# A change to a kernel

A Trainium2 kernel in Tile for eight cores. Each change is traced through the code before it is run; then its result is given, and at the end why.

## The inputs

From the reference program:

~~~python
D_MODEL = 1024
BATCH = 1
SEQ = 512
DEPTH = 2
D_MIX = D_MODEL
HEAD_DIM = 64
H_FOX = 6
FOX_W = H_FOX * HEAD_DIM
CONV_GROUPS = 4
CONV_W = CONV_GROUPS * HEAD_DIM
CONV_K = 3
H_MLA = 6
Q_LORA = 256
KV_LORA = 256
QK_NOPE = 64
QK_ROPE = 32
V_DIM = 64
MLA_W = H_MLA * V_DIM
N_OUT_HEADS = D_MIX // HEAD_DIM
IN_W = 3 * FOX_W + H_FOX + 3 * CONV_W + Q_LORA + KV_LORA + QK_ROPE
ROPE_THETA = 10000.0
Q_BLOCK = 128
D_FF = 2816
N_EXPERTS = 8
TOP_K = 2
D_EXPERT = 3584
MOE_BLOCK = 128
N_DENSE = (DEPTH + 1) // 2
N_MOE = DEPTH // 2
ALPHA = (2 * DEPTH) ** 0.25
BETA = (8 * DEPTH) ** -0.25
LN_EPS = 1e-5
RMS_EPS = 1e-6
kernel_name = 'hybrid_fox_conv_mla_deepnorm_moe'
_drawn_inputs = setup_float32
def setup_float32(seed: int = 0) -> dict:
    key = jax.random.key(0)
    ks = jax.random.split(key, 24)
    def nrm(k, shape, scale):
        return jax.random.normal(k, shape, jnp.float32) * scale
    return {
        'x': nrm(ks[0], (BATCH, SEQ, D_MODEL), 1.0),
        'c': nrm(ks[1], (BATCH, D_MODEL), 1.0),
        'w_mod': nrm(ks[2], (DEPTH, D_MODEL, 6 * D_MODEL), 0.3 * D_MODEL ** -0.5),
        'b_mod': nrm(ks[3], (DEPTH, 6 * D_MODEL), 0.02),
        'w_in': nrm(ks[4], (DEPTH, D_MODEL, IN_W), D_MODEL ** -0.5),
        'b_fgate': jnp.linspace(1.0, 5.0, H_FOX, dtype=jnp.float32)[None, :] + nrm(ks[5], (DEPTH, H_FOX), 0.1),
        'w_conv': nrm(ks[6], (DEPTH, CONV_K, CONV_W), CONV_K ** -0.5),
        'q_norm_g': 1.0 + nrm(ks[7], (DEPTH, Q_LORA), 0.02),
        'kv_norm_g': 1.0 + nrm(ks[8], (DEPTH, KV_LORA), 0.02),
        'w_uq': nrm(ks[9], (DEPTH, Q_LORA, H_MLA * (QK_NOPE + QK_ROPE)), Q_LORA ** -0.5),
        'w_ukv': nrm(ks[10], (DEPTH, KV_LORA, H_MLA * (QK_NOPE + V_DIM)), KV_LORA ** -0.5),
        'head_norm_g': 1.0 + nrm(ks[11], (DEPTH, D_MIX), 0.02),
        'w_o': nrm(ks[12], (DEPTH, D_MIX, D_MODEL), BETA * D_MIX ** -0.5),
        'ln1_g': 1.0 + nrm(ks[13], (DEPTH, D_MODEL), 0.02),
        'ln1_b': nrm(ks[14], (DEPTH, D_MODEL), 0.02),
        'ln2_g': 1.0 + nrm(ks[15], (DEPTH, D_MODEL), 0.02),
        'ln2_b': nrm(ks[16], (DEPTH, D_MODEL), 0.02),
        'ffn_w_gate': nrm(ks[17], (N_DENSE, D_MODEL, D_FF), D_MODEL ** -0.5),
        'ffn_w_up': nrm(ks[18], (N_DENSE, D_MODEL, D_FF), D_MODEL ** -0.5),
        'ffn_w_down': nrm(ks[19], (N_DENSE, D_FF, D_MODEL), BETA * D_FF ** -0.5),
        'router_w': nrm(ks[20], (N_MOE, D_MODEL, N_EXPERTS), D_MODEL ** -0.5),
        'exp_w_gate': nrm(ks[21], (N_MOE, N_EXPERTS, D_MODEL, D_EXPERT), D_MODEL ** -0.5),
        'exp_w_up': nrm(ks[22], (N_MOE, N_EXPERTS, D_MODEL, D_EXPERT), D_MODEL ** -0.5),
        'exp_w_down': nrm(ks[23], (N_MOE, N_EXPERTS, D_EXPERT, D_MODEL), BETA * D_EXPERT ** -0.5),
    }
def setup_float32(seed=0):
    import zlib
    import numpy as np
    out = dict(_drawn_inputs(seed))
    spreads = {}
    factors = {'q_norm_g': 8.0, 'kv_norm_g': 5.372, 'head_norm_g': 4.138}
    for name, (base, spread) in spreads.items():
        noise = np.random.default_rng([zlib.crc32(name.encode()), seed]).standard_normal(out[name].shape)
        drawn = base * np.exp(spread * noise) if base else spread * noise
        out[name] = jnp.asarray(drawn.astype(out[name].dtype))
    for name, factor in factors.items():
        out[name] = (out[name] * factor).astype(out[name].dtype)
    return out
def setup_inputs():
    return {k: jnp.asarray(v).astype(jnp.bfloat16) for k, v in setup_float32(0).items()}
~~~

## The kernel

This version passes the check below. Parts that the changes do not touch are left out, as marked.

~~~python
import numpy as np
from concourse import mybir
from concourse.dve_ops import TENSOR_MUL_SAT
import concourse.bass as bass
F32 = mybir.dt.float32
F16 = mybir.dt.float16
BF16 = mybir.dt.bfloat16
I32 = mybir.dt.int32
U32 = mybir.dt.uint32
ACT = mybir.ActivationFunctionType
ALU = mybir.AluOpType
AX = mybir.AxisListType
# ... lines 13 to 15 left out
def input_shard_spec():
    return {
        "x": (None, CORES, None),
        "w_mod": (None, None, CORES),
        "ffn_w_gate": (None, None, CORES),
        "ffn_w_up": (None, None, CORES),
        "ffn_w_down": (None, CORES, None),
        "exp_w_gate": (None, None, None, CORES),
        "exp_w_up": (None, None, None, CORES),
        "exp_w_down": (None, None, CORES, None),
# ... lines 26 to 34 stand in the diff
    base[64:128, 192:256] = 1.0 / 64
    for p in range(3):
        for a in range(2):
            for j in range(3):
                base[32 * j + 2 * p + a, 256 + p * 128 + a * 64:256 + p * 128 + (a + 1) * 64] = 1.0
    mask = np.zeros((8, 128, 512), np.float32)
    for r in range(8):
        q = r * 64 + np.arange(64)
        m = np.where(np.arange(512)[None, :] <= q[:, None], 0.0, -1e30)
        mask[r, 0:64] = m
        mask[r, 64:128] = m
    inv = 10000.0 ** (-np.arange(0, 32, 2, dtype=np.float32) / np.float32(32))
    ang = np.arange(512, dtype=np.float32)[None, :] * inv[:, None].astype(np.float32)
    cos, sin = np.cos(ang), np.sin(ang)
    rope = np.zeros((8, 32, 2, 64), np.float32)
    for r in range(8):
        s = slice(r * 64, r * 64 + 64)
        rope[r, 0:16, 0] = cos[:, s]
        rope[r, 16:32, 0] = cos[:, s]
        rope[r, 0:16, 1] = sin[:, s]
        rope[r, 16:32, 1] = sin[:, s]
    sio = np.zeros((8, 64, 128), np.float32) + 128 * np.arange(8)[:, None, None] + np.arange(128)
    return base, mask.astype(np.float32), rope.astype(np.float32), sio.astype(np.float32)
def kernel(tc, ins, outs):
    nc = tc.nc
    pid = nc.partition_id()
    base_np, mask_np, rope_np, sio_np = _tables()
    t_base = nc.inline_tensor(base_np, name="tbase")
    t_mask = nc.inline_tensor(mask_np, name="tmask")
    t_rope = nc.inline_tensor(rope_np, name="trope")
    t_sio = nc.inline_tensor(sio_np, name="tsio")
    from contextlib import ExitStack
    with ExitStack() as st:
# ... lines 68 to 73 stand in the diff
        sp = st1.enter_context(tc.sbuf_pool(name="small", bufs=1))
        sp2 = st1.enter_context(tc.sbuf_pool(name="small2", bufs=2))
        def big():
            return eb.tile([128, 11264], BF16, name="eb", tag="eb")
        def ps(shape, dt=F32):
            return pp.tile(shape, dt, tag="ps", name="ps")
        mm = nc.tensor.matmul
        SYNC = mybir.DependencyInfo(mybir.DependencyClass.Sync, mybir.DependencyReason.DATA)
        def load(out, in_, after=None):
            d = nc.sync.dma_start(out=out, in_=in_)
            if after is not None:
                tc.add_manual_dep(d.ins, after.ins.name, SYNC, reason="load window")
            return d
        def act_table(name):
            tc.keep_in_program_order(nc.scalar.preload_act_table_set(name))
        V = nc.vector
# ... lines 90 to 175 stand in the diff
        V.memset(onesb[:], 1.0 / 1024)
        ones256 = cp.tile([128, 128], BF16, name="ones256")
        V.memset(ones256[:], 1.0 / 256)
        eps_ln = cp.tile([128, 1], F32, name="eps_ln")
        V.memset(eps_ln[:], 1e-5)
        eps_rms = cp.tile([128, 1], F32, name="eps_rms")
        V.memset(eps_rms[:], 1e-6)
        bfg32 = cp.tile([6, 2], F32, name="bfg32")
        V.tensor_copy(bfg32[:], bfg[:])
        pA = ps([128, 104], BF16)
        nc.tensor.transpose(pA[:], vecA[:], idb[0:104, 0:104])
        vA = cp.tile([128, 104], F32, name="vA")
        V.tensor_copy(vA[:], pA[:])
        pB = ps([128, 100], BF16)
        nc.tensor.transpose(pB[:], vecB[:], idb[0:100, 0:100])
        vB = cp.tile([128, 100], F32, name="vB")
        V.tensor_copy(vB[:], pB[:])
        vG = cp.tile([128, 64], F32, name="vG")
        V.tensor_scalar(vG[:], vB[:, 0:64], ALPHA, None, op0=ALU.mult)
        def avec(n, l):
            return vG[:, VB[n] + l * 8:VB[n] + (l + 1) * 8]
        def vec(n, l, cnt):
            return vB[:, VB[n] + l * cnt:VB[n] + (l + 1) * cnt]
        pX = ps([128, 8, 64], BF16)
        for k in range(8):
            nc.tensor.transpose(pX[:, k, :], x_tok[:, k * 128:(k + 1) * 128], idb[0:64, 0:64])
# ... lines 202 to 204 left out
        nc.gpsimd.tensor_scalar(xA[:], xT[:], ALPHA, None, op0=ALU.mult)
        ce = cp.tile([128, 8], F32, name="ce")
        S.activation(ce[:], vA[:, 96:104], ACT.Exp, scale=-1.0)
        V.tensor_scalar(ce[:], ce[:], 1.0, None, op0=ALU.add)
        V.reciprocal(ce[:], ce[:])
        V.tensor_tensor(ce[:], ce[:], vA[:, 96:104], op=ALU.mult)
        chl = cp.tile([128, 8, 2], BF16, name="chl")
# ... lines 212 to 218 stand in the diff
                    mm(pM[:, j, :], lhsT=wm[l][:, k, j * 128:(j + 1) * 128], rhs=chl[:, k, :],
                       start=(k == 0), stop=(k == 7))
            mine = cp.tile([128, 6], F32, name=f"modmine{l}")
            V.tensor_reduce(mine[:], pM[:], axis=AX.X, op=ALU.add)
            every = cp.tile([128, 8, 6], F32, name=f"modall{l}")
            with tc.collective(replica_groups=GROUPS, shared_outs=[every[:]], sems=1) as cc:
                inc = cc.remote_dma_broadcast_einops(every[:], mine[:], remote_sem=cc.sems[0], repeat="R p f -> S p R f")
                cc.wait_inc(cc.sems[0], inc, acquire=[every[:]])
            mod = cp.tile([128, 48], F32, name=f"mod{l}")
            V.tensor_tensor(mod[:], every[:].rearrange("p r f -> p (r f)"), vA[:, l * 48:(l + 1) * 48], op=ALU.add)
# ... lines 229 to 234 stand in the diff
            return v.unsqueeze(2).to_broadcast([v.shape[0], v.shape[1], n])
        def combine(g, b, scale, shift, name):
            A = cp.tile([128, 8], F32, name=name + "A")
            B = cp.tile([128, 8], F32, name=name + "B")
            V.tensor_tensor(A[:], g, scale, op=ALU.mult)
            V.tensor_tensor(B[:], b, scale, op=ALU.mult)
            V.tensor_tensor(B[:], B[:], shift, op=ALU.add)
            return A[:], B[:]
        def affine(n, A, B):
            h32 = sp.tile([128, 8, 64], F32, name="h32", tag="G")
            hi = sp2.tile([128, 8, 64], F16, name="h_hi")
            for k in range(8):
                V.tensor_scalar(h32[:, k, :], n[:, k, :], A[:, k:k + 1], B[:, k:k + 1], op0=ALU.mult, op1=ALU.add)
                if k % 4 == 3:
                    S.copy(hi[:, k - 3:k + 1, :], h32[:, k - 3:k + 1, :])
            return h32, hi
        def layer_norm(ys, gate, ax):
            r = sp.tile([128, 8, 64], F32, name="ln_r", tag="Fc")
            r16 = sp.tile([128, 8, 64], F16, name="ln_r16")
            sq = sp.tile([128, 8, 64], BF16, name="ln_sq")
            for k in range(8):
                V.scalar_tensor_tensor(out=r[:, k, :], in0=ys(k), scalar=gate[:, k:k + 1], in1=ax[:, k, :],
                                       op0=ALU.mult, op1=ALU.add)
# ... lines 258 to 261 left out
            for i, src in enumerate((r16, sq)):
                for k in range(8):
                    mm(pm[:, i, :], lhsT=onesb[:], rhs=src[:, k, :], start=(k == 0), stop=(k == 7))
            st_ = sp.tile([128, 4, 64], F32, name="ln_st")
            V.tensor_copy(st_[:, 0, :], pm[:, 0, :])
            V.tensor_tensor(st_[:, 1, :], st_[:, 0, :], st_[:, 0, :], op=ALU.mult)
# ... lines 268 to 271 left out
            for h in range(2):
                V.tensor_tensor(r[:, 4 * h:4 * h + 4], r[:, 4 * h:4 * h + 4], bcm(st_[:, 2, :], 4), op=ALU.mult)
            return r
        def bcm(v, n=8):
            return v.unsqueeze(1).to_broadcast([128, n, 64])
        def residual(n, g, b, pool=None):
            x = (pool or sp2).tile([128, 8, 64], F32, name="xT")
# ... lines 279 to 294 stand in the diff
                nc.gpsimd.tensor_copy(wq[:, k, :, 112:128], uq[:, k, :, 64:80])
            def proj(out, c0, m, lo=False, wt=None):
                n = 16 if lo else 8
                i = 0
                for src in ((hhi, hlo) if lo else (hhi,)):
                    for k in range(8):
                        lw = win[:, k, c0:c0 + m] if wt is None else wt[:, k, c0:c0 + m]
                        mm(out, lhsT=lw, rhs=src[:, k, :], start=(i == 0), stop=(i == n - 1))
# ... lines 303 to 313 left out
            for g in range(2):
                for t in range(2):
                    mm(pS[:, g, :], lhsT=ones256[:], rhs=lsq[:, g * 2 + t, :], start=(t == 0), stop=(t == 1))
# ... lines 317 to 332 left out
            for t in range(4):
                gcol = vec("q_norm_g" if t < 2 else "kv_norm_g", l, 2)[:, t % 2:t % 2 + 1]
                V.scalar_tensor_tensor(out=lat[:, t, :], in0=lat[:, t, :], scalar=gcol, in1=lrs[:, t // 2, :],
                                       op0=ALU.mult, op1=ALU.mult)
# ... lines 337 to 341 left out
            V.tensor_tensor(u[:, :, 2:66], cg[:], pU[:, 4:6, :], op=ALU.mult)
# ... lines 343 to 349 left out
            V.scalar_tensor_tensor(out=fa[:], in0=fx[:], scalar=-1.0, in1=fx[:], op0=ALU.mult, op1=ALU.max)
# ... lines 351 to 353 left out
            lf = sp.tile([6, 64], F32, name="lf")
            V.tensor_tensor(lf[:], fx[:], fa[:], op=ALU.subtract)
            kf = sp.tile([128, 3, 64], F16, name="kf")
            S.copy(kf[:], pK[:])
# ... lines 358 to 364 stand in the diff
                    for k in range(2):
                        mm(pKM[:, h, :], lhsT=ukv[:, k, h, 0:64], rhs=src[:, 2 + k, :], start=(i == 0), stop=(i == 3))
                        i += 1
            pVM = ps([64, 6, 64])
            i = 0
            for src in (lhi, llo):
                for k in range(2):
                    mm(pVM[:], lhsT=src[:, 2 + k, :], rhs=ukv[:, k, :, 64:128], start=(i == 0), stop=(i == 3))
                    i += 1
            km = sp.tile([96, 6, 64], F16, name="km")
# ... lines 375 to 378 left out
            V.tensor_tensor(kr1[64:96], pR[64:96, :], rope[64:96, 0, :], op=ALU.mult)
            V.tensor_tensor(kr2[64:96], pR[96:128, :], rope[64:96, 1, :], op=ALU.mult)
            V.tensor_tensor(km[64:96], kr1[64:96].unsqueeze(1).to_broadcast([32, 6, 64]),
                            kr2[64:96].unsqueeze(1).to_broadcast([32, 6, 64]), op=ALU.add)
            kfa = ap.tile([128, 8, 3, 64], F16, name="kfa")
            kma = ap.tile([96, 8, 6, 64], F16, name="kma")
            vas = [ap.tile([128, 8, 384], F16, name=f"vsa{g}", tag=f"vsa{g}") for g in range(2)]
            lfa = ap.tile([6, 8, 64], F32, name="lfa", tag="xtok")
            hla = ap.tile([128, 8, 4], F32, name="hla")
            shared = [lfa[:], hla[:], kfa[:], vas[0][0:64], kma[:], vas[1][0:64]]
# ... lines 389 to 405 left out
            for h in range(6):
                i = 0
                for src in (lhi, llo):
                    for k in range(2):
                        mm(pQM[:, h, :], lhsT=wq[:, k, h, :], rhs=src[:, k, :], start=(i == 0), stop=(i == 3))
                        i += 1
            qm = sp.tile([96, 6, 64], F16, name="qm")
# ... lines 413 to 415 left out
            V.tensor_tensor(qr1[64:96], pQM[64:96], rope[64:96, 0, :].unsqueeze(1).to_broadcast([32, 6, 64]), op=ALU.mult)
            V.tensor_tensor(qr2[64:96], pQM[96:128], rope[64:96, 1, :].unsqueeze(1).to_broadcast([32, 6, 64]), op=ALU.mult)
# ... lines 418 to 420 left out
            if l == 0:
                V.memset(ones6[:], 1.0)
                mixer.ones6 = ones6
                fst = ap.tile([96, 512], BF16, name="fst")
                V.memset(fst[:], 0.0)
                mixer.fst = fst
            fst = mixer.fst
            V.tensor_tensor_scan(out=Fc[:], data0=mixer.ones6[:], data1=lfa[:].rearrange("p r f -> p (r f)"), initial=0.0,
                                 op0=ALU.mult, op1=ALU.add)
            G = sp.tile([6, 512], F32, name="G", tag="G")
            V.tensor_scalar(G[:], Fc[:], -8.0, None, op0=ALU.mult)
            V.tensor_copy(fst[0:6, :], G[:])
            V.tensor_tensor(G[:], G[:], fst[0:6, :], op=ALU.subtract)
            V.tensor_copy(fst[32:38, :], G[:])
# ... lines 435 to 446 stand in the diff
                    for a in range(2):
                        o_ = pS_[a * 64:(a + 1) * 64]
                        if grp == 0:
                            mm(o_, lhsT=qf[a * 64:(a + 1) * 64, p, :], rhs=kfa[a * 64:(a + 1) * 64, :, p, :],
                               start=True, stop=False, skip_group_check=True)
                        else:
                            mm(o_, lhsT=qm[:, 2 * p + a, :], rhs=kma[:, :, 2 * p + a, :], start=True, stop=True)
                    if grp == 0:
                        mm(pS_[:], lhsT=sel[:, p, :], rhs=fst[:], start=False, stop=True, skip_group_check=True)
                    sm = sp2.tile([128, 512], F32, name="sm", tag="sm")
                    mx = sp2.tile([128, 1], F32, name="mx")
                    V.tensor_tensor_reduce(out=sm[:], in0=pS_[:].rearrange("p r f -> p (r f)"), in1=mask[:], op0=ALU.add,
                                           op1=ALU.min, scale=-sc, scalar=3.0e38, accum_out=mx[:])
                    pr = sp2.tile([128, 512], F16, name="pr")
# ... lines 461 to 463 left out
                    dg = sp2.tile([128, 128], F16, name="dg")
                    V.tensor_scalar(dg[:], id16[:], den[:, 1:2], None, op0=ALU.mult)
                    pT = ps([128, 4, 128])
                    for b in range(4):
                        mm(pT[:, b, :], lhsT=pr[:, b * 128:(b + 1) * 128], rhs=dg[:], start=True, stop=True)
                    pt = sp2.tile([128, 4, 128], F16, name="pt")
# ... lines 470 to 479 left out
            V.tensor_copy(u[:, :, 0:2], hz[:, bass.ds(pid, 1), :].rearrange("p o (t j) -> p (o t) j", t=2))
            cw = vec("w_conv", l, 6)
            for t in range(2):
                cv = sp2.tile([128, 64], F32, name="cv")
                V.tensor_scalar(cv[:], u[:, t, 0:64], cw[:, t:t + 1], None, op0=ALU.mult)
                V.scalar_tensor_tensor(out=cv[:], in0=u[:, t, 1:65], scalar=cw[:, 2 + t:3 + t], in1=cv[:], op0=ALU.mult, op1=ALU.add)
                V.scalar_tensor_tensor(out=cv[:], in0=u[:, t, 2:66], scalar=cw[:, 4 + t:5 + t], in1=cv[:], op0=ALU.mult, op1=ALU.add)
                V.tensor_tensor(oT[:, 3 + t, :], cv[:], bg[:, t, :], op=ALU.mult)
# ... lines 488 to 490 left out
            mm(pN[:], lhsT=blk[:], rhs=osq[:], start=True, stop=True)
# ... lines 492 to 494 left out
            V.tensor_tensor(ors[:], ors[:], bc(vec("head_norm_g", l, 8)), op=ALU.mult)
            on = sp.tile([128, 8, 64], F16, name="on")
            V.tensor_tensor(on[:], oT[:], ors[:], op=ALU.mult)
            pYs = []
            for m in range(8):
# ... lines 500 to 506 stand in the diff
        ones16 = cp.tile([128, 64], F16, name="ones16")
        V.memset(ones16[:], 1.0)
        def exchange_h(hhi, extra=None):
            ha = ap.tile([128, 8, 8, 64], F16, name="ha", tag="ha")
            outs_ = [ha[:]]
            if extra is not None:
                outs_.append(extra[0][:])
            with tc.collective(replica_groups=GROUPS, shared_outs=outs_, sems=1) as cc:
                tot = cc.remote_dma_broadcast_einops(ha[:].rearrange("p r k f -> p r (k f)"), hhi[:].rearrange("p k f -> p (k f)"),
                                                     remote_sem=cc.sems[0], repeat="R p f -> S p R f")
                if extra is not None:
                    tot += cc.remote_dma_broadcast_einops(extra[0][:].rearrange("p r k f -> p r (k f)"),
                                                          extra[1][:].rearrange("p k f -> p (k f)"),
                                                          remote_sem=cc.sems[0], repeat="R p f -> S p R f")
                cc.wait_inc(cc.sems[0], tot, acquire=outs_)
            return ha
        def reduce_scatter(send):
            recv = ap.tile([128, 8, 512], F16, name="recv", tag="ha")
            with tc.collective(replica_groups=GROUPS, shared_outs=[recv[:]], sems=1) as cc:
                inc = cc.remote_dma_broadcast_einops(recv[:], send[:], remote_sem=cc.sems[0], rearrange="R p S f -> S p R f")
                cc.wait_inc(cc.sems[0], inc, acquire=[recv[:]])
            pYs = []
# ... lines 529 to 535 stand in the diff
            t = sp.tile([128, 3, 512], F16, name="t_ff")
            for j, width in enumerate((128, 128, 96)):
                pg = ps([128, 8, 64])
# ... lines 539 to 559 stand in the diff
        act_table("natural_log_exp_and_others")
        send = ap.tile([128, 8, 8, 64], F16, name="send", tag="vsa0")
        for m in range(8):
            pd = ps([128, 8, 64])
            for j, width in enumerate((128, 128, 96)):
# ... lines 565 to 576 stand in the diff
        pay = cp.tile([64, 4], F32, name="pay")
        htok = cp.tile([64, 1024], BF16, name="htok")
        pl = ps([64, 8])
        for k in range(8):
            mm(pl[:], lhsT=hhi[:, k, :], rhs=rtr[:, k, :], start=(k == 0), stop=(k == 7))
        pT = ps([64, 8, 128], F16)
        for k in range(8):
            nc.tensor.transpose(pT[:, k, :], hhi[:, k, :], id16[:])
# ... lines 585 to 587 left out
        V.max(out=m8[:], in_=lg[:])
        mi = sp.tile([64, 8], U32, name="mi")
        V.max_index(out=mi[:], in_max=m8[:], in_values=lg[:])
# ... lines 591 to 595 left out
        V.tensor_scalar(pay[:, 2:3], w1[:, 1:2], 1.0, None, op0=ALU.add)
        V.reciprocal(pay[:, 2:3], pay[:, 2:3])
        V.tensor_tensor(pay[:, 3:4], w1[:, 1:2], pay[:, 2:3], op=ALU.mult)
        st1.close()
# ... lines 600 to 606 stand in the diff
        with tc.collective(replica_groups=GROUPS, shared_outs=[pall[:], hall[:]], sems=2) as cc:
            i0 = cc.remote_dma_broadcast_einops(pall[:], pay[:], remote_sem=cc.sems[0], repeat="R p f -> S p R f")
            i1 = cc.remote_dma_broadcast_einops(hall[:], htok[:], remote_sem=cc.sems[1], repeat="R p f -> S p R f")
            cc.wait_inc(cc.sems[0], i0, acquire=[pall[:]])
            cc.wait_inc(cc.sems[1], i1, acquire=[hall[:]])
        mk = sp.tile([64, 2, 8, 8], F32, name="mk")
        for c in range(2):
            V.tensor_tensor(mk[:, c], iota8.unsqueeze(1).to_broadcast([64, 8, 8]),
                            pall[:, :, c:c + 1].to_broadcast([64, 8, 8]), op=ALU.is_equal)
# ... lines 616 to 618 left out
        mm(pP[:], lhsT=tri[:], rhs=mall[:], start=True, stop=False, skip_group_check=True)
        for R in range(7):
            mm(pP[:, R + 1:8, :], lhsT=one1[0:64, 0:64], rhs=mall[:, R, :].unsqueeze(1).to_broadcast([64, 7 - R, 8]),
               start=False, stop=(R == 6), skip_group_check=True)
        pC = ps([64, 8])
        for R in range(8):
            mm(pC[:], lhsT=one1[0:64, 0:64], rhs=mall[:, R, :], start=(R == 0), stop=(R == 7))
        tot = sp.tile([64, 3, 8], F32, name="tot")
        V.tensor_copy(tot[:, 0], pC[:])
        V.tensor_tensor_scan(out=tot[:, 1], data0=ones8[:], data1=tot[:, 0], initial=0.0, op0=ALU.mult, op1=ALU.add)
        V.tensor_tensor(tot[:, 1], tot[:, 1], tot[:, 0], op=ALU.subtract)
        V.tensor_scalar(tot[:, 2], tot[:, 0], 1.0, None, op0=ALU.max)
        cnt = sp.tile([1, 2, 8], I32, name="cnt")
        V.tensor_copy(cnt[:], tot[0:1, 1:3])
# ... lines 633 to 635 left out
        for c in range(2):
            V.tensor_tensor(mk[:, c], mk[:, c], pos[:], op=ALU.mult)
        V.tensor_reduce(sl[:], mk[:], axis=AX.X, op=ALU.add)
        oh1 = sp.tile([64, 8, 128], BF16, name="oh1", tag="Fc")
        oh = sp.tile([64, 8, 128], BF16, name="oh", tag="oh")
        for R in range(8):
            V.tensor_scalar(oh1[:, R, :], siota[:], sl[:, 0, R:R + 1], None, op0=ALU.is_equal)
            V.scalar_tensor_tensor(out=oh[:, R, :], in0=siota[:], scalar=sl[:, 1, R:R + 1], in1=oh1[:, R, :],
                                   op0=ALU.is_equal, op1=ALU.add)
        xb = sp.tile([128, 8, 128], BF16, name="xb", tag="xb")
        for half in range(2):
            px = ps([128, 4, 128])
# ... lines 648 to 655 stand in the diff
        nc.gpsimd.tensor_copy(wtk[:, :, 1], pall[:, :, 3])
        nc.gpsimd.tensor_tensor(wtk[:, :, 3], pall[:, :, 2], pall[:, :, 3], op=ALU.subtract)
        pI = ps([128, 2])
        for R in range(8):
            mm(pI[:], lhsT=oh[:, R, :], rhs=wtk[:, R, 0:2], start=(R == 0), stop=False)
        for R in range(8):
            mm(pI[:], lhsT=oh1[:, R, :], rhs=wtk[:, R, 2:4], start=False, stop=(R == 7))
        sinf = sp.tile([128, 2], F32, name="sinf")
        V.tensor_copy(sinf[:], pI[:])
        xs = mp.tile([128, 8, 1536], BF16, name="xs", tag="xs")
        sall = sp.tile([128, 8, 2], F32, name="sall")
        nc.gpsimd.memset(xs[:, :, 1024:1536], 0.0)
        with tc.collective(replica_groups=GROUPS, shared_outs=[xs[:], sall[:]], sems=1) as cc:
            inc = 0
            for k in range(8):
                inc += cc.remote_dma_broadcast_einops(xs[:, k, 0:1024].rearrange("p (R s) -> p R s", R=8), xb[:, k, :],
# ... lines 672 to 702 stand in the diff
                    pg, pu = ps([128, 512]), ps([128, 512])
                    for p_, c0 in ((pg, j * 128), (pu, 512 + j * 128)):
                        for k in range(8):
                            mm(p_[:].shape_from_register(n_p), lhsT=wgu[:, k, c0:c0 + 128],
                               rhs=xe[:, k, :].shape_from_register(n_p), start=(k == 0), stop=(k == 7))
                    g_, u_, w_ = pg[:], pu[:], 128
                else:
                    pg = ps([128, 512])
                    for k in range(8):
                        mm(pg[:].shape_from_register(n_p),
                           lhsT=wgu[:, k, 384:512],
                           rhs=xe[:, k, :].shape_from_register(n_p), start=(k == 0), stop=(k == 7))
                    g_, u_, w_ = pg[0:64], pg[64:128], 64
                sg = sp2.tile([128, 512], F16, name="sg")
# ... lines 717 to 719 left out
            for m in range(8):
                pd = ps([128, 512])
                for j in range(4):
                    mm(pd[:].shape_from_register(n_p), lhsT=wd[:, j, m * 128:(m + 1) * 128],
                       rhs=t[:, j, :].shape_from_register(n_p), start=(j == 0), stop=(j == 3))
                if m % 2:
# ... lines 726 to 732 stand in the diff
            inc = cc.remote_dma_broadcast_einops(yr[:], send[:, :, 0:1024], remote_sem=cc.sems[0], rearrange="R p S f -> S p R f")
            cc.wait_inc(cc.sems[0], inc, acquire=[yr[:]])
        ys = sp.tile([128, 8, 128], F16, name="ys", tag="xb")
        for half in range(2):
            pq = ps([128, 4, 128])
            for b in range(4):
                for r in range(8):
                    c0 = (half * 4 + b) * 128
                    mm(pq[:, b, :], lhsT=yr[:, r, c0:c0 + 128], rhs=id16[:], start=(r == 0), stop=(r == 7))
            (S.copy if half else V.tensor_copy)(ys[:, half * 4:half * 4 + 4, :], pq[:])
        po = ps([128, 512])
        for b in range(8):
            mm(po[:], lhsT=ys[:, b, :], rhs=wsc[:, b, :], start=(b == 0), stop=(b == 7))
        yo = sp.tile([128, 8, 64], F16, name="yo")
        V.tensor_copy(yo[:], po[:].rearrange("p (r f) -> p r f", r=8))
        yT = sp.tile([128, 8, 64], F16, name="yT")
        with tc.collective(replica_groups=GROUPS, shared_outs=[yT[:]], sems=1) as cc:
            inc = cc.remote_dma_broadcast_einops(yT[:], yo[:], remote_sem=cc.sems[0], rearrange="R p S f -> S p R f")
# ... lines 751 to 754 left out
        for k in range(8):
            V.tensor_scalar(xb[:, k, :], n[:, k, :], g_[:, k:k + 1], b_[:, k:k + 1], op0=ALU.mult, op1=ALU.add)
# ... lines 757 to 759 left out
        xs = sp.tile([64, 1024], BF16, name="xsend", tag="oh")
        V.tensor_copy(xs[:], pT[:].rearrange("p k f -> p (k f)"))
        xa = mp.tile([64, 8, 1024], BF16, name="xa", tag="xs")
        with tc.collective(replica_groups=GROUPS, shared_outs=[xa[:]], sems=1) as cc:
            inc = cc.remote_dma_broadcast_einops(xa[:], xs[:], remote_sem=cc.sems[0], repeat="R p f -> S p R f")
            cc.wait_inc(cc.sems[0], inc, acquire=[xa[:]])
        nc.sync.dma_start(out=outs[0][0].rearrange("(r p) d -> p r d", p=64), in_=xa[:])
~~~

## The check

Each version is built for the chip and then run in the instruction-level simulator with its race detector on. The run must end, and the outputs must be finite and agree with the reference within bounds. A version can fail by a data race, a semaphore race, a deadlock, NaN or inf, wrong values, a read of memory that it has not written, or a refusal by the build. The simulator fills memory that was never written with NaN and refuses most reads of bytes that still belong to an earlier tile. Tile gives a tile its slot at its first write; tiles of one tag take their slots in the order in which the code first writes them, while other ready work may be reordered; a deadlock over slots is found when the kernel is built.

## Change 1, to the kernel above

~~~diff
--- before.py
+++ after.py
@@ -26,9 +26,9 @@
     }
 def _tables():
     base = np.zeros((128, 1232), np.float32)
-    base[0:64, 640:704] = np.triu(np.ones((64, 64)), 1)
+    base[0:64, 512:576] = np.triu(np.ones((64, 64)), 1)
     base[:, 704:712] = np.arange(8)
-    base[0:64, 712:720] = np.arange(64)[:, None] + 64 * np.arange(8)[None, :]
+    base[0:64, 584:592] = np.arange(64)[:, None] + 64 * np.arange(8)[None, :]
     base[:, 720:1232] = np.arange(512)
     base[:, 0:128] = np.eye(128)
     base[0:64, 128:192] = 1.0 / 64
@@ -68,6 +68,8 @@
         cp = st.enter_context(tc.sbuf_pool(name="const", bufs=1))
         eb = st.enter_context(tc.sbuf_pool(name="eb", bufs=2))
         pp = st.enter_context(tc.psum_pool(name="ps", bufs=8))
+        wip = st.enter_context(tc.sbuf_pool(name="wip", bufs=1))
+        st.enter_context(tc.manual_schedule(engines={mybir.EngineType.SP}))
         st1 = ExitStack()
         wp = st1.enter_context(tc.sbuf_pool(name="wts", bufs=1))
         ap = st1.enter_context(tc.sbuf_pool(name="act", bufs=1))
@@ -90,86 +92,102 @@
         S = nc.scalar
         act_table("natural_log_exp_and_others")
         x_tok = ap.tile([64, 1024], BF16, name="x_tok", tag="xtok")
-        nc.sync.dma_start(out=x_tok[:], in_=ins["x"][0])
         vecA = cp.tile([104, 128], BF16, name="vecA")
-        nc.sync.dma_start(out=vecA[96:104, :], in_=ins["c"][0].rearrange("(k p) -> k p", p=128))
-        nc.sync.dma_start(out=vecA[0:96, :], in_=ins["b_mod"].rearrange("l (g p) -> (l g) p", p=128))
-        base = cp.tile([128, 1232], F32, name="base")
-        nc.sync.dma_start(out=base[:], in_=t_base[:, :])
-        wm = [big()[:, 0:6144].rearrange("p (k n) -> p k n", k=8)]
-        nc.sync.dma_start(out=wm[0], in_=ins["w_mod"][0].rearrange("(k p) n -> p k n", p=128))
+        load(vecA[96:104, :], ins["c"][0].rearrange("(k p) -> k p", p=128))
+        ident = cp.tile([128, 128], F32, name="ident")
+        load(ident[:], t_base[:, 0:128])
+        load(x_tok[:], ins["x"][0])
+        wm = []
+        def load_mod(l):
+            t = big()[:, 0:6144].rearrange("p (k n) -> p k n", k=8)
+            src = ins["w_mod"][l].rearrange("(k p) n -> p k n", p=128)
+            wm.append(t)
+            for k in range(0, 8, 4):
+                load(t[:, k:k + 4], src[:, k:k + 4])
+        load_mod(0)
+        load(vecA[0:96, :], ins["b_mod"].rearrange("l (g p) -> (l g) p", p=128))
         vecB = cp.tile([100, 128], BF16, name="vecB")
         o = 0
         VB = {}
+        small = []
         for n, cnt in (("ln1_g", 16), ("ln1_b", 16), ("ln2_g", 16), ("ln2_b", 16), ("head_norm_g", 16),
                        ("q_norm_g", 4), ("kv_norm_g", 4)):
-            nc.sync.dma_start(out=vecB[o:o + cnt, :], in_=ins[n].rearrange("l (k p) -> (l k) p", p=128))
+            small.append((vecB[o:o + cnt, :], ins[n].rearrange("l (k p) -> (l k) p", p=128)))
             VB[n] = o
             o += cnt
-        nc.sync.dma_start(out=vecB[o:o + 12, :], in_=ins["w_conv"].rearrange("l j (t p) -> (l j t) p", p=128))
+        small.append((vecB[o:o + 12, :], ins["w_conv"].rearrange("l j (t p) -> (l j t) p", p=128)))
         VB["w_conv"] = o
         bfg = cp.tile([6, 2], BF16, name="bfg")
-        nc.sync.dma_start(out=bfg[:], in_=ins["b_fgate"].rearrange("l h -> h l"))
+        small.append((bfg[:], ins["b_fgate"].rearrange("l h -> h l")))
+        rope = cp.tile([96, 2, 64], F32, name="rope")
+        small.append((rope[64:96], t_rope[bass.ds(pid, 1)].rearrange("o p a f -> (o p) a f")))
+        base = cp.tile([128, 592], F32, name="base")
+        small.append((base[:], t_base[:, 128:720]))
         mask = ap.tile([128, 512], F32, name="mask")
-        nc.sync.dma_start(out=mask[:], in_=t_mask[bass.ds(pid, 1), :, :].rearrange("o p f -> (o p) f"))
-        rope = cp.tile([96, 2, 64], F32, name="rope")
-        nc.sync.dma_start(out=rope[64:96], in_=t_rope[bass.ds(pid, 1)].rearrange("o p a f -> (o p) a f"))
-        siota = cp.tile([64, 128], F32, name="siota")
-        nc.sync.dma_start(out=siota[:], in_=t_sio[bass.ds(pid, 1)].rearrange("o p f -> (o p) f"))
-        rtr = cp.tile([128, 8, 8], BF16, name="rtr")
-        nc.sync.dma_start(out=rtr[:], in_=ins["router_w"][0].rearrange("(k p) e -> p k e", p=128))
-        def load_mixer_weights(l):
-            w = {}
-            w["in"] = wp.tile([128, 8, 2470], BF16, name="w_in", tag="w_in")
+        small.append((mask[:], t_mask[bass.ds(pid, 1), :, :].rearrange("o p f -> (o p) f")))
+        def load_in(l, after=None):
+            t = wip.tile([128, 19760], BF16, name="w_in", tag="w_in")[:].rearrange("p (k n) -> p k n", k=8)
             src = ins["w_in"][l].rearrange("(k p) n -> p k n", p=128)
             for k in range(8):
-                nc.sync.dma_start(out=w["in"][:, k, :], in_=src[:, k, :])
-            w["uq"] = wp.tile([128, 2, 576], BF16, name="w_uq")
-            nc.sync.dma_start(out=w["uq"][:], in_=ins["w_uq"][l].rearrange("(k p) n -> p k n", p=128))
-            w["ukv"] = wp.tile([128, 2, 768], BF16, name="w_ukv")
-            nc.sync.dma_start(out=w["ukv"][:], in_=ins["w_ukv"][l].rearrange("(k p) n -> p k n", p=128))
-            w["o"] = wp.tile([128, 8, 1024], BF16, name="w_o", tag="w_o")
-            nc.sync.dma_start(out=w["o"][:], in_=ins["w_o"][l].rearrange("(k p) n -> p k n", p=128))
-            return w
-        W0 = load_mixer_weights(0)
-        wm.append(big()[:, 0:6144].rearrange("p (k n) -> p k n", k=8))
-        nc.sync.dma_start(out=wm[1], in_=ins["w_mod"][1].rearrange("(k p) n -> p k n", p=128))
-        ffn = big()
-        wfg = ffn[:, 0:2816].rearrange("p (k n) -> p k n", k=8)
-        wfu = ffn[:, 2816:5632].rearrange("p (k n) -> p k n", k=8)
-        wfd = ffn[:, 5632:8704].rearrange("p (j n) -> p j n", j=3)
-        nc.sync.dma_start(out=wfg, in_=ins["ffn_w_gate"][0].rearrange("(k p) n -> p k n", p=128))
-        nc.sync.dma_start(out=wfu, in_=ins["ffn_w_up"][0].rearrange("(k p) n -> p k n", p=128))
-        nc.sync.dma_start(out=wfd[:, 0:2], in_=ins["ffn_w_down"][0][0:256].rearrange("(j p) n -> p j n", p=128))
-        nc.sync.dma_start(out=wfd[0:96, 2], in_=ins["ffn_w_down"][0][256:352])
-        def load_expert(e, t):
+                load(t[:, k, :], src[:, k, :], after if k == 0 else None)
+                if l == 0:
+                    for _ in range(2):
+                        if small:
+                            load(*small.pop(0))
+            return t
+        def load_up(l, after=None):
+            uq = wp.tile([128, 2, 576], BF16, name="w_uq")
+            load(uq[:], ins["w_uq"][l].rearrange("(k p) n -> p k n", p=128), after)
+            ukv = wp.tile([128, 2, 768], BF16, name="w_ukv")
+            load(ukv[:], ins["w_ukv"][l].rearrange("(k p) n -> p k n", p=128))
+            return uq, ukv
+        def load_o(l, after):
+            t = wp.tile([128, 8, 1024], BF16, name="w_o", tag="w_o")
+            src = ins["w_o"][l].rearrange("(k p) n -> p k n", p=128)
+            for k in range(0, 8, 2):
+                load(t[:, k:k + 2], src[:, k:k + 2], after if k == 0 else None)
+            return t
+        def load_ffn(after=None):
+            ffn = big()
+            wfg = ffn[:, 0:2816].rearrange("p (k n) -> p k n", k=8)
+            wfu = ffn[:, 2816:5632].rearrange("p (k n) -> p k n", k=8)
+            wfd = ffn[:, 5632:8704].rearrange("p (j n) -> p j n", j=3)
+            load(wfg, ins["ffn_w_gate"][0].rearrange("(k p) n -> p k n", p=128), after)
+            load(wfu, ins["ffn_w_up"][0].rearrange("(k p) n -> p k n", p=128))
+            load(wfd[:, 0:2], ins["ffn_w_down"][0][0:256].rearrange("(j p) n -> p j n", p=128))
+            load(wfd[0:96, 2], ins["ffn_w_down"][0][256:352])
+            return wfg, wfu, wfd
+        win0 = load_in(0)
+        while small:
+            load(*small.pop(0))
+        up0 = load_up(0)
+        def load_expert(e, t, after=None):
             wgu = t[:, 0:7168].rearrange("p (k n) -> p k n", k=8)
             wd = t[:, 7168:11264].rearrange("p (j n) -> p j n", j=4)
-            nc.sync.dma_start(out=wgu[:, :, 0:448], in_=ins["exp_w_gate"][0, e].rearrange("(k p) n -> p k n", p=128))
+            load(wgu[:, :, 0:448], ins["exp_w_gate"][0, e].rearrange("(k p) n -> p k n", p=128), after)
             up = ins["exp_w_up"][0, e].rearrange("(k p) n -> p k n", p=128)
-            nc.sync.dma_start(out=wgu[:, :, 512:896], in_=up[:, :, 0:384])
-            nc.sync.dma_start(out=wgu[:, :, 448:512], in_=up[:, :, 384:448])
-            nc.sync.dma_start(out=wd[:, 0:3], in_=ins["exp_w_down"][0, e, 0:384].rearrange("(j p) n -> p j n", p=128))
+            load(wgu[:, :, 512:896], up[:, :, 0:384])
+            load(wgu[:, :, 448:512], up[:, :, 384:448])
+            load(wd[:, 0:3], ins["exp_w_down"][0, e, 0:384].rearrange("(j p) n -> p j n", p=128))
             nc.gpsimd.memset(wd[64:128, 3], 0.0)
-            nc.sync.dma_start(out=wd[0:64, 3], in_=ins["exp_w_down"][0, e, 384:448])
+            load(wd[0:64, 3], ins["exp_w_down"][0, e, 384:448])
             return wgu, wd
         id16 = cp.tile([128, 128], F16, name="id16")
-        V.tensor_copy(id16[:], base[:, 0:128])
+        V.tensor_copy(id16[:], ident[:])
         idb = cp.tile([128, 128], BF16, name="idb")
-        V.tensor_copy(idb[:], base[:, 0:128])
+        V.tensor_copy(idb[:], ident[:])
         blk = cp.tile([128, 128], BF16, name="blk")
-        V.tensor_copy(blk[:], base[:, 128:256])
+        V.tensor_copy(blk[:], base[:, 0:128])
         sel = cp.tile([96, 3, 128], BF16, name="sel")
-        V.tensor_copy(sel[:], base[0:96, 256:640].rearrange("p (a b) -> p a b", a=3))
+        V.tensor_copy(sel[:], base[0:96, 128:512].rearrange("p (a b) -> p a b", a=3))
         tri = cp.tile([64, 64], BF16, name="tri")
-        V.tensor_copy(tri[:], base[0:64, 640:704])
+        V.tensor_copy(tri[:], base[0:64, 512:576])
         one1 = cp.tile([64, 64], BF16, name="one1")
         V.memset(one1[:], 1.0)
         ones8 = cp.tile([64, 8], F32, name="ones8")
         V.memset(ones8[:], 1.0)
-        iota8 = base[0:64, 704:712]
-        tokid = base[0:64, 712:720]
-        tiota = base[:, 720:1232]
+        iota8 = base[0:64, 576:584]
+        tokid = base[0:64, 584:592]
         ones32 = cp.tile([128, 128], F32, name="ones32")
         V.memset(ones32[:], 1.0 / 1024)
         onesb = cp.tile([128, 128], BF16, name="onesb")
@@ -212,7 +230,7 @@
         V.tensor_copy(chl[:, :, 0], ce[:])
         V.tensor_tensor(chl[:, :, 1], ce[:], chl[:, :, 0], op=ALU.subtract)
         mods = []
-        for l in range(2):
+        def modulation(l):
             pM = ps([128, 6, 2])
             for j in range(6):
                 for k in range(8):
@@ -229,6 +247,7 @@
             for c in (1, 2, 4, 5):
                 V.tensor_scalar(mod[:, c * 8:(c + 1) * 8], mod[:, c * 8:(c + 1) * 8], 1.0, None, op0=ALU.add)
             mods.append(mod)
+        modulation(0)
         def chunk(l, c):
             return mods[l][:, c * 8:(c + 1) * 8]
         def bc(v, n=64):
@@ -279,16 +298,16 @@
             nc.gpsimd.tensor_tensor(x[:], n[:], bc(g), op=ALU.mult)
             nc.gpsimd.tensor_tensor(x[:], x[:], bc(b), op=ALU.add)
             return x
-        def mixer(l, w, h32, hhi):
+        def mixer(l, win, up, h32, hhi, after_exchange):
             hlo = sp.tile([128, 8, 64], F16, name="h_lo")
             V.tensor_tensor(hlo[:], h32[:], hhi[:], op=ALU.subtract)
-            win = w["in"]
+            w_uq, w_ukv = up
             wkr = wp.tile([128, 8, 64], BF16, name="wkr")
             nc.gpsimd.tensor_copy(wkr[:, :, 0:32], win[:, :, 2438:2470])
             nc.gpsimd.tensor_scalar(wkr[:, :, 32:48], win[:, :, 2454:2470], -1.0, None, op0=ALU.mult)
             nc.gpsimd.tensor_copy(wkr[:, :, 48:64], win[:, :, 2438:2454])
             wq = wp.tile([128, 2, 6, 128], BF16, name="wq")
-            uq = w["uq"][:].rearrange("p k (h d) -> p k h d", h=6)
+            uq = w_uq[:].rearrange("p k (h d) -> p k h d", h=6)
             for k in range(2):
                 nc.gpsimd.tensor_copy(wq[:, k, :, 0:96], uq[:, k])
                 nc.gpsimd.tensor_scalar(wq[:, k, :, 96:112], uq[:, k, :, 80:96], -1.0, None, op0=ALU.mult)
@@ -358,7 +377,7 @@
             vs = sp.tile([64, 2, 384], F16, name="vs")
             S.copy(vs[:, 0], pV[:])
             pKM = ps([64, 6, 64])
-            ukv = w["ukv"][:].rearrange("p k (h d) -> p k h d", h=6)
+            ukv = w_ukv[:].rearrange("p k (h d) -> p k h d", h=6)
             for h in range(6):
                 i = 0
                 for src in (lhi, llo):
@@ -435,12 +454,14 @@
             gm = sp.tile([6, 512], BF16, name="gm")
             V.tensor_copy(gm[:], G[:])
             V.tensor_tensor(fst[64:70, :], G[:], gm[:], op=ALU.subtract)
+            for va in vas:
+                vv = va[:].rearrange("p (b two) f -> p b two f", two=2)
+                arrived = V.tensor_copy(vv[64:128, :, 0, :], vv[0:64, :, 1, :])
+            w_o = after_exchange(arrived)
             oT = sp.tile([128, 8, 64], F32, name="oT")
             for grp in range(2):
                 sc = 0.125 if grp == 0 else 96.0 ** -0.5
                 va = vas[grp]
-                vv = va[:].rearrange("p (b two) f -> p b two f", two=2)
-                V.tensor_copy(vv[64:128, :, 0, :], vv[0:64, :, 1, :])
                 pO = ps([128, 3, 64])
                 for p in range(3):
                     pS_ = ps([128, 8, 64])
@@ -500,7 +521,7 @@
                 if m % 2 == 0:
                     pYs.append(ps([128, 2, 64]))
                 for t in range(8):
-                    mm(pYs[-1][:, m % 2, :], lhsT=w["o"][:, t, m * 128:(m + 1) * 128], rhs=on[:, t, :], start=(t == 0), stop=(t == 7))
+                    mm(pYs[-1][:, m % 2, :], lhsT=w_o[:, t, m * 128:(m + 1) * 128], rhs=on[:, t, :], start=(t == 0), stop=(t == 7))
             return lambda k: pYs[k // 2][:, k % 2, :]
         hz = cp.tile([128, 9, 4], F32, name="hz")
         V.memset(hz[:], 0.0)
@@ -529,7 +550,7 @@
             for h in range(2):
                 pY = ps([128, 4, 64])
                 for r in range(8):
-                    mm(pY[:], lhsT=id16[:], rhs=recv[:, r, h * 256:(h + 1) * 256], start=(r == 0), stop=(r == 7))
+                    X["rs_mm"] = mm(pY[:], lhsT=id16[:], rhs=recv[:, r, h * 256:(h + 1) * 256], start=(r == 0), stop=(r == 7))
                 pYs.append(pY)
             return lambda k: pYs[k // 4][:, k % 4, :]
         def ffn_hidden(wg, wu, ha):
@@ -539,21 +560,29 @@
                 pu = ps([128, 8, 64])
                 c0 = j * 128
                 for k in range(8):
-                    mm(pg[0:width], lhsT=wg[:, k, c0:c0 + width], rhs=ha[:, :, k, :], start=(k == 0), stop=(k == 7))
+                    X["ffn_mm"] = mm(pg[0:width], lhsT=wg[:, k, c0:c0 + width], rhs=ha[:, :, k, :], start=(k == 0), stop=(k == 7))
                 for k in range(8):
                     mm(pu[0:width], lhsT=wu[:, k, c0:c0 + width], rhs=ha[:, :, k, :], start=(k == 0), stop=(k == 7))
+                if j == 0:
+                    X["win1"] = load_in(1, X["ffn_mm"])
                 sg = sp2.tile([128, 512], F32, name="sg", tag="sm")
                 S.activation(sg[0:width], pg[0:width].rearrange("p r f -> p (r f)"), ACT.Silu)
                 V.tensor_tensor(t[0:width, j, :], sg[0:width], pu[0:width].rearrange("p r f -> p (r f)"), op=ALU.mult)
             return t
         h32, hhi = affine(xT, chunk(0, 1), chunk(0, 0))
         A, B = combine(vec("ln1_g", 0, 8), vec("ln1_b", 0, 8), chunk(0, 4), chunk(0, 3), "c0")
-        pY = mixer(0, W0, h32, hhi)
+        X = {}
+        def window0(inst):
+            w_o = load_o(0, inst)
+            X["ffn"] = load_ffn()
+            load_mod(1)
+            return w_o
+        pY = mixer(0, win0, up0, h32, hhi, window0)
+        modulation(1)
         n = layer_norm(pY, chunk(0, 2), xA)
         h32, hhi = affine(n, A, B)
         xA = residual(n, avec("ln1_g", 0), avec("ln1_b", 0))
-        W1 = load_mixer_weights(1)
-        EW = [load_expert(e, big()) for e in range(2)]
+        wfg, wfu, wfd = X["ffn"]
         act_table("silu_and_others")
         ha = exchange_h(hhi)
         t = ffn_hidden(wfg, wfu, ha)
@@ -565,12 +594,26 @@
                 mm(pd[:], lhsT=wfd[0:width, j, m * 128:(m + 1) * 128], rhs=t[0:width, j, :], start=(j == 0), stop=(j == 2))
             (V.tensor_copy if m % 2 else S.copy)(send[:, :, m, :], pd[:])
         pY = reduce_scatter(send[:].rearrange("p s m f -> p s (m f)"))
+        up1 = load_up(1, X["rs_mm"])
+        EW = [load_expert(0, big())]
         n = layer_norm(pY, chunk(0, 5), xA)
         A, B = combine(vec("ln2_g", 0, 8), vec("ln2_b", 0, 8), chunk(1, 1), chunk(1, 0), "c1")
         h32, hhi = affine(n, A, B)
         xA = residual(n, avec("ln2_g", 0), avec("ln2_b", 0))
         A, B = combine(vec("ln1_g", 1, 8), vec("ln1_b", 1, 8), chunk(1, 4), chunk(1, 3), "c2")
-        pY = mixer(1, W1, h32, hhi)
+        def window1(inst):
+            w_o = load_o(1, inst)
+            load(siota[:], t_sio[bass.ds(pid, 1)].rearrange("o p f -> (o p) f"))
+            load(rtr[:], ins["router_w"][0].rearrange("(k p) e -> p k e", p=128))
+            load(tiota[:], t_base[:, 720:1232])
+            EW.append(load_expert(1, big()))
+            X["w2"] = wip.tile([128, 19760], BF16, name="w_in", tag="w_in")
+            EW.append(load_expert(2, X["w2"][:, 0:11264]))
+            return w_o
+        siota = cp.tile([64, 128], F32, name="siota")
+        rtr = cp.tile([128, 8, 8], BF16, name="rtr")
+        tiota = cp.tile([128, 512], F32, name="tiota")
+        pY = mixer(1, X["win1"], up1, h32, hhi, window1)
         n = layer_norm(pY, chunk(1, 2), xA)
         h32, hhi = affine(n, A, B)
         xA = residual(n, avec("ln1_g", 1), avec("ln1_b", 1), cp)
@@ -600,7 +643,6 @@
         mp = st.enter_context(tc.sbuf_pool(name="moe", bufs=1))
         sp = st.enter_context(tc.sbuf_pool(name="small3", bufs=1))
         sp2 = st.enter_context(tc.sbuf_pool(name="small4", bufs=2))
-        EW += [load_expert(e, mp.tile([128, 11264], BF16, name=f"eb{e}", tag=f"eb{e}")) for e in (2, 3)]
         pall = sp.tile([64, 8, 4], F32, name="pall")
         hall = mp.tile([64, 8, 1024], BF16, name="hall", tag="send")
         act_table("silu_and_others")
@@ -648,8 +690,9 @@
             for kk in range(4):
                 k = half * 4 + kk
                 for R in range(8):
-                    mm(px[:, kk, :], lhsT=hall[:, R, k * 128:(k + 1) * 128], rhs=oh[:, R, :], start=(R == 0), stop=(R == 7))
+                    X["hall"] = mm(px[:, kk, :], lhsT=hall[:, R, k * 128:(k + 1) * 128], rhs=oh[:, R, :], start=(R == 0), stop=(R == 7))
             (S.copy if half else V.tensor_copy)(xb[:, half * 4:half * 4 + 4, :], px[:])
+        t3 = mp.tile([128, 11264], BF16, name="eb3", tag="eb3")
         wtk = sp.tile([64, 8, 4], F16, name="wtk")
         nc.gpsimd.memset(wtk[:], 0.0)
         nc.gpsimd.tensor_copy(wtk[:, :, 0], tokid)
@@ -672,31 +715,41 @@
                                                       remote_sem=cc.sems[0], repeat="R p s -> S p R s")
             inc += cc.remote_dma_broadcast_einops(sall[:], sinf[:], remote_sem=cc.sems[0], repeat="R p s -> S p R s")
             cc.wait_inc(cc.sems[0], inc, acquire=[xs[:], sall[:]])
-        wsc = mp.tile([128, 8, 512], F16, name="wsc")
+        wsc = X["w2"][:, 11264:15360].bitcast(F16).rearrange("p (b n) -> p b n", b=8)
         for b in range(8):
-            nc.gpsimd.tensor_scalar(wsc[:, b, :], tiota, sall[:, b, 0:1], sall[:, b, 1:2], op0=ALU.is_equal, op1=ALU.mult)
+            nc.gpsimd.tensor_scalar(wsc[:, b, :], tiota[:], sall[:, b, 0:1], sall[:, b, 1:2], op0=ALU.is_equal, op1=ALU.mult)
         def width(eng, e, i):
             r = eng.value_load(cnt[0:1, 1, e:e + 1], min_val=1, max_val=512)
             h = eng.shape_register(i)
             eng.move_shape([h], [[(1, r)]])
             return h
-        ye = mp.tile([128, 8, 512], F16, name="ye")
-        nc.gpsimd.memset(ye[:], 0.0)
+        ye = X["w2"][:, 15360:19456].bitcast(F16).rearrange("p (b n) -> p b n", b=8)
+        nc.gpsimd.memset(ye, 0.0)
         tex = [mp.tile([128, 4, 512], BF16, name=f"t_ex{i}") for i in range(2)]
         for i in range(2):
             nc.gpsimd.memset(tex[i][64:128, 3, :], 0.0)
         npe = [width(nc.tensor, e, e) for e in range(8)]
         send = mp.tile([128, 8, 1536], F16, name="send", tag="send")
         for e in range(8):
-            if e >= 4:
-                EW.append(load_expert(e, big() if e < 6 else mp.tile([128, 11264], BF16, name=f"eb{e}", tag=f"eb{e - 4}")))
+            if e >= 3:
+                if e == 3:
+                    t = t3
+                elif e == 6:
+                    t = X["w2"][:, 0:11264]
+                elif e == 7:
+                    t = mp.tile([128, 11264], BF16, name="eb7", tag="eb3")
+                elif e > 3:
+                    t = big()
+                EW.append(load_expert(e, t, X["xs_cp"] if e == 3 else None))
             wgu, wd = EW[e]
             n_p = npe[e]
             n_a = width(nc.scalar, e, e % 2)
             n_v = width(nc.vector, e, e % 2)
             base_v = nc.vector.value_load(cnt[0:1, 0, e:e + 1], min_val=0, max_val=1024)
             xe = sp2.tile([128, 8, 512], BF16, name="xe")
-            V.tensor_copy(xe[:], xs[:, :, bass.ds(base_v, 512)])
+            cp_ = V.tensor_copy(xe[:], xs[:, :, bass.ds(base_v, 512)])
+            if e == 0:
+                X["xs_cp"] = cp_
             t = tex[e % 2]
             for j in range(4):
                 if j < 3:
@@ -726,7 +779,7 @@
                     S.activation(ye[:, m, :].shape_from_register(n_a), pd[:].shape_from_register(n_a), ACT.Copy)
                 else:
                     V.tensor_copy(ye[:, m, :].shape_from_register(n_v), pd[:].shape_from_register(n_v))
-            V.tensor_copy(send[:, :, bass.ds(base_v, 512)], ye[:])
+            V.tensor_copy(send[:, :, bass.ds(base_v, 512)], ye)
         act_table("natural_log_exp_and_others")
         yr = mp.tile([128, 8, 1024], F16, name="yr", tag="xs")
         with tc.collective(replica_groups=GROUPS, shared_outs=[yr[:]], sems=1) as cc:
~~~

### Trace

1. Hunks in order.
 - `_tables`: the triangle block moves to host columns 512:576, the token-id block to 584:592.
 - Pools: new `wip`, bufs 1, in `st`; SP put under `manual_schedule`.
 - Loads: `ident` takes `t_base[:, 0:128]`; `base` becomes [128, 592] from `t_base[:, 128:720]`; `wm`, `w_in`, `w_uq`, `w_ukv`, `w_o`, ffn and expert loads go through helpers, all but that of `wm` with an `after`.
 - Constants: `blk`, `sel`, `tri`, `iota8`, `tokid` get new columns of `base`; `tiota` becomes its own tile.
 - `modulation` is a function, called for 0 early and for 1 after mixer 0.
 - Mixer: the `vv` copies are hoisted before the `grp` loop, `after_exchange` returns `w_o`.
 - `reduce_scatter` and `ffn_hidden` store matmuls in `X`; `win1` is loaded within `ffn_hidden`.
 - Windows 0 and 1; `X["w2"]` holds expert 2, then `wsc` and `ye`.
 - MoE: `t3` and tag `eb3`; expert slots chosen at e >= 3.

2. The constant table has two column numberings, host and tile. Tile column c of `base` is host column c + 128, from `load` of `t_base[:, 128:720]` (592 columns, equal to the tile's width).
 - `blk`: tile 0:128 is host 128:256. The host writes 1/64 at 128:192 and 192:256. Matches.
 - `sel`: tile 128:512 is host 256:640. The host writes ones at `256 + p * 128 + a * 64`, ending at 640 for p=2, a=1. The range matches.
 - `iota8`: tile 576:584 is host 704:712, where `base[:, 704:712] = np.arange(8)` stands. Matches.
 - `tri`: tile 512:576 is host 640:704. Which line writes host 640:704?
 - `tokid`: tile 584:592 is host 712:720. Which line writes host 712:720?

3. The host writers after the change are 512:576, 704:712, 584:592, 720:1232, 0:128, 128:192, 192:256 and the `sel` ones in 256:640. None covers 640:704 or 712:720, so both stay at `np.zeros`. The triangle was given tile numbering in the host array, although the load already subtracts 128. Hence `tri` is all zeros and `tokid` is all zeros.

4. The displaced blocks land inside host 256:640, which is `sel`. For p=2, a=0 spans host 512:576 and a=1 spans 576:640. The triangle is written first in rows 0:64, and the later loop assigns ones only in rows 4, 36, 68 (a=0) and 5, 37, 69 (a=1). So `sel[0:64, 2, 0:64]` keeps the triangle in its other rows, and `sel[0:64, 2, 72:80]` holds ids from 0 to 511 outside the rows that were overwritten.
 Do those rows meet nonzero data? `fst` is zero except rows 0:6, 32:38 and 64:70, which carry the gate sums. Row 0 of the triangle is one in columns 1 to 63, so `mm(pS_[:], lhsT=sel[:, p, :], rhs=fst[:]...)` at p=2 adds head 0's scaled gate sum to head 4's scores for queries 1 to 63, and more from rows 1, 2, 3, 5. Attention of heads 4 and 5 is wrong in both layers. The scores stay finite: the row maximum is taken after the mask, and finite products reach it.

5. Consequence of zero `tri`: `mm(pP[:], lhsT=tri[:], rhs=mall[:], start=True...)` gives 0 rather than the count of earlier tokens in the same 64-token block. Only the whole-block counts for earlier R remain. Tokens of one block choosing one expert get the same position, so `oh` has equal columns and `xb` sums several tokens into a slot while others stay empty. The lines that finish `pos` are left out, but no printed line gives another source of the within-block rank.
 Zero `tokid`: `nc.gpsimd.tensor_copy(wtk[:, :, 0], tokid)` makes `sinf[:, 0]` depend on no token index, so `wsc` compares `tiota` with a zero index and sends every expert row to token column 0. Other tokens receive no expert output. Finite, but far from the reference.

6. Is there an earlier stop? SP now runs in program order; every `after` names an instruction already emitted: `arrived`, `ffn_mm`, `rs_mm`, `xs_cp` from e=0 used at e=3. Slots of `eb` (2): wm0, ffn, then wm1 once modulation 0 has read wm0; expert 0 after `rs_mm`, when wm1 and ffn are both read; expert 1 likewise. At e=4 and e=5 `big()` needs experts 0 and 1 finished, which precede. `w_in` (1 slot): win0, win1 during `ffn_hidden`, w2 in window 1. The visible readers of win1 are before the window; some mixer lines are left out. No cycle appears in the printed lines.

7. `X["w2"]` columns: expert 2 in 0:11264, `wsc` 11264:15360 (8×512 two-byte elements), `ye` 15360:19456, all within 19760. Expert 6 overwrites 0:11264 after expert 2's matmuls; same tile, so the access history orders it. `wsc` and `ye` are written by GpSimd in SBUF before their readers, legal for that engine. `ye` is an access pattern now, and `V.tensor_copy(..., ye)` uses it so.

8. Expert list indices: EW has three entries on entering the loop, and e=3 to 7 append one each, so `EW[e]` is right. `t` is reassigned to `tex` only after the load.

9. `modulation(1)` follows mixer 0; live PSUM then is four `pYs` plus `pM` and later the norm's tile, under 8. `mods[1]` is first read in `chunk(1, 1)` afterwards. The hoisted `vv` copies write partitions 64:128 from 0:64 of the same exchanged tiles, before both groups read them. `siota`, `rtr`, `tiota` are loaded in window 1, ahead of the MoE reads.

10. Space. Constants: 4928 bytes before; `base` 2368 + `ident` 512 + `tiota` 2048 = 4928 now. In the MoE part `wip` adds 39520 bytes, while one 22528-byte expert slot and `wsc` and `ye` at 8192 each leave: net +608 bytes. The full total cannot be formed with lines left out; growth is small, so a refusal is only a small possibility.

11. Weighing. Orders, slots and indices close on the printed lines. The table offset is certain on every schedule: it is plain data, hits attention in the first layer and then the routing. All results remain finite by the arithmetic followed: the max-shifted softmax is bounded, and colliding slots only add moderate values. The race detector and the build have nothing to object to in a wrong constant. The forecast is wrong values at the output comparison, with heads 4 and 5 already off in layer 0.

Verdict before the run: it gives wrong values (chance of passing: 2 in 100).

### Result

The version produced NaN or inf.

~~~text
concourse.bass_interp.WorkerFailure: Worker process crashed during simulation: 3 (exit code 1), 7 (exit code 1)
Worker 3 raised bass_rust.NonfiniteError: yo_3687 has 35 nonfinite elements, 0.42724609375%
(The other workers' errors are in this exception's `raised`, and on stderr.)
~~~

## Trying a fix

Steps 3 and 5 found it: zero `tri` and `tokid` pile token sums and all expert rows into token column 0. `yo_3687` on worker 3 is F16; its 35 nonfinite elements likely overflow there, against step 5's finite forecast. Both host blocks need columns 640:704 and 712:720.

~~~diff
--- before.py
+++ after.py
@@ -27,7 +27,7 @@
 def _tables():
     base = np.zeros((128, 1232), np.float32)
-    base[0:64, 512:576] = np.triu(np.ones((64, 64)), 1)
+    base[0:64, 640:704] = np.triu(np.ones((64, 64)), 1)
     base[:, 704:712] = np.arange(8)
-    base[0:64, 584:592] = np.arange(64)[:, None] + 64 * np.arange(8)[None, :]
+    base[0:64, 712:720] = np.arange(64)[:, None] + 64 * np.arange(8)[None, :]
     base[:, 720:1232] = np.arange(512)
     base[:, 0:128] = np.eye(128)
~~~

Loading `t_base[:, 128:720]` now puts the triangle at tile 512:576 and the ids at 584:592, where `tri` and `tokid` read them, and `sel` is clean again. No instruction, tile or space total changes. The failing run already reached `yo`, so the new loads and slots built and ran that far. What remains is a fault hidden by the early stop, in late values or a race near the end. Chance of passing: 90 in 100.

The patched version passed the check.

The run confirms that the two restored table blocks cure the fault, with the split loads, `ident` and windows kept; the patched version was not run on a chip. Nothing is given up. No run tested either hunk alone or measured the overflow. Moving only the readers' columns of `base` would not mend it: the two blocks would still lie inside `sel`'s host columns 256:640, and the ones of `sel` would still overwrite rows 4 and 36 of the triangle. "pile token sums and all expert rows into token column 0" joins two effects: zero `tri` makes tokens share expert slots; zero `tokid` fills column 0. The sharing of slots is inferred from the printed lines, since the lines that finish `pos` are left out.

## Why change 1 failed

The rule comes from the code: a column of a partly loaded tile is the host column minus the load's offset, and only one side may subtract it. Before the change `base` held the whole table, so both numberings agreed. Any inf would likely arise where `V.tensor_copy(yo[:], po[:]...)` narrows F32 sums to F16. On a chip the harm would remain, since the constants are plain data: expert output would go to the wrong token, whether or not inf appears.

The trace in hindsight. Steps 2 to 5 found the two misplaced blocks and their consumers. The false statements are step 5's "Finite, but far from the reference" and step 11's "All results remain finite by the arithmetic followed". The forecast of wrong values at the output comparison is false with them: the run stopped earlier. Step 11's "colliding slots only add moderate values" was asserted without a magnitude. Step 5's "`oh` has equal columns" is also wrong in detail: tokens are the partitions of `oh`, so colliding tokens hold ones in the same column.

The printed `yo = sp.tile([128, 8, 64], F16, name="yo")` shows the narrow dtype. A column that normally receives a token's two expert rows received every occupied slot's row, many of them built from several tokens. That made F16 overflow a candidate ahead of the final comparison, though its exact size could only be estimated.

The fault of step 4, stray triangle and id values inside `sel`, is real in the failing version. The patched version has neither it nor the zero `tri` and `tokid`. The arithmetic of steps 9 and 10 recounts correctly.

To carry over. When a table is split into several tiles, translate each host column through the load's offset; and when an index constant turns out zero, follow the sums that pile up in one column to the first narrow dtype, here F16, before calling the result finite.
